# A change to a kernel

A Trainium2 kernel in raw Bass. Each change is traced through the code before it is run; then its result is given, and at the end why.

## The inputs

From the reference program:

~~~python
D_MODEL = 2048
BATCH = 1
SEQ = 512
DEPTH = 1
DEC_BATCH = 8
DEC_SEQ = 8
PAST_LEN = 512
PAGE_SIZE = 128
HEAD_DIM = 128
ATTN_HEADS = 8
DIL_GROUPS = ((128, 1), (512, 4), (2048, 16))
N_DIL = len(DIL_GROUPS)
ATTN_WIDTH = ATTN_HEADS * HEAD_DIM
QKV_WIDTH = N_DIL * ATTN_WIDTH
CHUNK = 128
GMLP_GROUPS = 8
GMLP_GROUP_DIM = 128
GMLP_WIDTH = GMLP_GROUPS * GMLP_GROUP_DIM
ROPE_THETA = 10000.0
LN_EPS = 1e-5
DN_ALPHA = float(2 * DEPTH) ** 0.25
DN_BETA = float(8 * DEPTH) ** -0.25
SPLIT_SIZES = (QKV_WIDTH, QKV_WIDTH, QKV_WIDTH, ATTN_WIDTH, GMLP_WIDTH, GMLP_WIDTH, GMLP_WIDTH, D_MODEL, D_MODEL)
SPLIT_POINTS = tuple(int(s) for s in np.cumsum(SPLIT_SIZES)[:-1])
IN_WIDTH = int(sum(SPLIT_SIZES))
kernel_name = "gated_dilated_attn_gmlp_deepnorm_step"
_drawn_inputs = setup_inputs
def setup_inputs(seed: int = 0) -> dict:
    key = jax.random.key(seed)
    ks = jax.random.split(key, 24)
    f32 = jnp.float32
    def nrm(k, shape, scale):
        return jax.random.normal(k, shape, f32) * scale
    inp = {}
    inp['x_prompt'] = nrm(ks[0], (BATCH, SEQ, D_MODEL), 1.0)
    inp['x_sample'] = nrm(ks[1], (DEC_BATCH, DEC_SEQ, D_MODEL), 1.0)
    for g, (win, _) in enumerate(DIL_GROUPS):
        keep = min(win, PAST_LEN)
        shp = (DEPTH, DEC_BATCH, keep, ATTN_HEADS, HEAD_DIM)
        inp['cache_k_w%d' % win] = nrm(ks[2 + 2 * g], shp, 1.0)
        inp['cache_v_w%d' % win] = nrm(ks[3 + 2 * g], shp, 1.0)
    inp['w_in'] = nrm(ks[8], (DEPTH, D_MODEL, IN_WIDTH), D_MODEL ** -0.5)
    inp['b_in'] = nrm(ks[9], (DEPTH, IN_WIDTH), 0.01)
    inp['w_s'] = nrm(ks[10], (DEPTH, GMLP_GROUPS, CHUNK, CHUNK), CHUNK ** -0.5)
    inp['b_s'] = 1.0 + nrm(ks[11], (DEPTH, GMLP_GROUPS, CHUNK), 0.1)
    inp['ln_v_g'] = 1.0 + nrm(ks[12], (DEPTH, GMLP_WIDTH), 0.05)
    inp['ln_v_b'] = nrm(ks[13], (DEPTH, GMLP_WIDTH), 0.02)
    inp['w_o_a'] = nrm(ks[14], (DEPTH, GMLP_WIDTH, D_MODEL), DN_BETA * GMLP_WIDTH ** -0.5)
    inp['w_o_b'] = nrm(ks[15], (DEPTH, ATTN_WIDTH, D_MODEL), DN_BETA * ATTN_WIDTH ** -0.5)
    inp['w_out'] = nrm(ks[16], (DEPTH, D_MODEL, D_MODEL), DN_BETA * D_MODEL ** -0.5)
    inp['ln_g'] = 1.0 + nrm(ks[17], (DEPTH, D_MODEL), 0.05)
    inp['ln_b'] = nrm(ks[18], (DEPTH, D_MODEL), 0.02)
    return inp
def setup_inputs(seed=0):
    import zlib
    import numpy as np
    out = dict(_drawn_inputs(seed))
    spreads = {}
    factors = {'cache_k_w128': 8.0,
     'cache_v_w128': 8.0,
     'cache_k_w512': 8.0,
     'cache_v_w512': 8.0,
     'cache_k_w2048': 8.0,
     'cache_v_w2048': 8.0,
     'b_in': 4.732,
     'b_s': 8.0,
     'ln_v_b': 2.754,
     'w_o_b': 3.869,
     'ln_b': 2.846}
    for name, (base, spread) in spreads.items():
        noise = np.random.default_rng([zlib.crc32(name.encode()), seed]).standard_normal(out[name].shape)
        drawn = base * np.exp(spread * noise) if base else spread * noise
        out[name] = __import__('jax').numpy.asarray(drawn.astype(out[name].dtype))
    for name, factor in factors.items():
        out[name] = (out[name] * factor).astype(out[name].dtype)
    return out
~~~

## The kernel

This version passes the check below. Parts that the changes do not touch are left out, as marked.

~~~python
from contextlib import ExitStack
import numpy as np
import concourse.bass as bass
from concourse import mybir
F32 = mybir.dt.float32
F32R = mybir.dt.float32r
ALU = mybir.AluOpType
ACT = mybir.ActivationFunctionType
P = 128
D = 2048
SEQ = 512
DEC_B = 8
DEC_T = 8
SAMP = DEC_B * DEC_T
TOK = SEQ + SAMP
HALF = TOK // 2
HEADS = 8
GROUPS = 3
# ... lines 19 to 30 left out
MASKED = -3.0e38
CACHED = 7 * P
NEW = GROUPS * SAMP
KEYS = 3 * P
# ... lines 35 to 51 left out
RING = 3
# ... lines 53 to 89 left out
def build(nc, x_t, x_res, near_k, ones_k, units_k, cache_v, w_in, bias_t, w_st, w8_t, b_s, ln_v_g, ln_v_b, w_o_a, w_o_b,
# ... lines 91 to 100 left out
    with ExitStack() as ctx:
        sem = lambda name: ctx.enter_context(nc.semaphore(name))
        top = 229344
        def sb(name, shape, at, dt=F32, end=top):
            assert at % 4 == 0 and at + 4 * int(np.prod(shape[1:])) <= end, (name, at)
            return nc.alloc_sbuf_tensor_at(name, list(shape), dt, offset=at)
        def row_of(at, end):
            place = [at]
            def put(name, *shape, dt=F32):
                size = -(-4 * int(np.prod(shape)) // 32) * 32
                place[0] += size
                return sb(name, (P,) + shape, place[0] - size, dt, end)
            return put
        base = 16512
        ident, bias, small = sb("ident", [P, P], base), sb("bias", [P, 136], base + 512), sb("small", [P, 32], base + 1056)
        QUAD = 4 * HK * HALF
        X1 = base + 1184
# ... lines 118 to 122 left out
        xh = [sb(f"xh{i}", [P, HK, HALF], X1 + i * QUAD, F32R) for i in range(7)]
        xl = [sb(f"xl{i}", [P, HK, HALF], X1 + (13 - i) * QUAD, F32R) for i in range(7)]
        xf = [sb(f"xf{i}", [P, HK, HALF], X1 + (13 - i) * QUAD) for i in range(7)]
        x_as = lambda i: xf[i][:]
        bufs = [sb(f"w_{n}", [P, HK, P], WT + i * 4096) for i, n in enumerate("abcde")]
        buf_a, buf_b, buf_c, buf_d, buf_e = bufs
        wph = [sb(f"wph{i}", [P, HK, P], WT + (5 + i) * 4096, F32R) for i in range(3)]
        wpl = [sb(f"wpl{i}", [P, HK, P], WT + (8 + i) * 4096, F32R) for i in range(3)]
        w_of = (buf_a, buf_c, buf_a, buf_e, buf_b, buf_c, buf_d)
        put = row_of(R, top)
        s1, s2, s3 = put("s1", HALF), put("s2", HALF), put("s3", HALF)
        stage0 = put("stage0", 2, TOK)
        xs = [sb(f"xs{i}", [P, HK, HALF], R + 3 * 1152 + 4608 + i * QUAD) for i in range(3)]
        stage = [stage0, put("stage1", 2, TOK)]
        rot = put("rot", 2, TOK)
        vsort = sb("vsort", [P, 4, P], R + 3 * 1152 + 2 * 4608)
# ... lines 139 to 141 left out
        xpre = sb("xpre", [P, HK, HALF], top - QUAD)
        raw = sb("raw", [P, RING, QB, P], WT)
        wh = sb("wh", [P, RING, QB, P], WT + RING * 2048, F32R)
        wl = sb("wl", [P, RING, QB, P], WT + 2 * RING * 2048, F32R)
        put = row_of(FREE, X2)
        HEAD_ROW = 2 * GROUPS * TOK + GROUPS * 5 * P + TOK
        qkv = put("qkv", 2, HEAD_ROW)
        qz = put("qz", TOK)
        far_1, far_2, otmp = put("far_1", 4, SAMP), put("far_2", SAMP), put("otmp", SAMP)
        psn, smask, sums = put("psn", GROUPS, SAMP), put("smask", KEYS + NEW), put("sums", P)
        GQ = GROUPS * TOK
        qT = [[qkv[:, p, g * TOK:(g + 1) * TOK] for g in range(GROUPS)] for p in range(2)]
        kT = [[qkv[:, p, GQ + g * TOK:GQ + (g + 1) * TOK] for g in range(GROUPS)] for p in range(2)]
        vN = [[qkv[:, p, 2 * GQ + g * 5 * P:2 * GQ + (g + 1) * 5 * P].rearrange("p (c d) -> p c d", c=5)
               for g in range(GROUPS)] for p in range(2)]
        zt = [qkv[:, p, HEAD_ROW - TOK:] for p in range(2)]
        put = row_of(R2, top)
        gstage = put("gstage", TOK)
        place_v = R2 + 2304
        cache = put("cache", 4, 7, P)
        vl = sb("vl", [P, 4, 7, P], place_v, F32R)
# ... lines 163 to 177 stand in the diff
        lnvg, lnvb = sb("lnvg", [P, WIDTH], FREE + 2 * QUAD), sb("lnvb", [P, WIDTH], FREE + 2 * QUAD + 4096)
        ybh, ybl = sb("ybh", [P, HEADS, TOK], X1, F32R), sb("ybl", [P, HEADS, TOK], X1 + 2 * QUAD, F32R)
        yah, yal = sb("yah", [P, HEADS, TOK], X2, F32R), sb("yal", [P, HEADS, TOK], X2 + 2 * QUAD, F32R)
        put = row_of(R2, R)
        ostage = put("ostage", 2, TOK)
        gbuf = put("gbuf", 4, TOK)
        mtmp = put("mtmp", TOK)
        xn = sb("xn", [P, 2, 5, P], X2 + 3 * QUAD)
        rstat, rmv, shift = put("rstat", 5, KB, 6), put("rmv", 5, 2), put("shift", 5)
        put = row_of(R, top)
        vn = put("vn", 5, WIDTH)
        wct, bsb, w8 = put("wct", HEADS, P), put("bsb", HEADS, P), put("w8", HEADS, SAMP)
        ym = put("ym", TOK)
        tri, tri8 = put("tri", P), put("tri8", SAMP)
        vstat, vmv = put("vstat", 5, 2, 6), put("vmv", 5, 2)
        mh, ml = sb("mh", [P, KB, TOK], X1, F32R), sb("ml", [P, KB, TOK], R, F32R)
        lng, lnb = sb("lng", [P, D], FREE), sb("lnb", [P, D], FREE + 8192)
        res = sb("res", [P, 5, D], FREE + 4 * QUAD)
        acc = ctx.enter_context(nc.psum_tensor("acc", [P, 2, 1024], F32))
        turn = ctx.enter_context(nc.psum_tensor("turn", [P, 2, 512], F32))
# ... lines 198 to 207 stand in the diff
        b_in = [sem(f"b_in_{n}") for n in "abcd"]
        b_sum, b_round, b_split, b_used = sem("b_sum"), sem("b_round"), sem("b_split"), sem("b_used")
        s_copied, c_added, acted = sem("s_copied"), sem("c_added"), sem("acted")
        roped, tg_done, v_sorted = sem("roped"), sem("tg_done"), sem("v_sorted")
        item_turned, item_read = sem("item_turned"), sem("item_read")
        s_stored, v_stored, q_stored = [sem("s_stored0"), sem("s_stored1")], [sem("v_stored0"), sem("v_stored1")], sem("q_stored")
        rest_zero, pre_in, pre_round, pre_split = sem("rest_zero"), sem("pre_in"), sem("pre_round"), sem("pre_split")
        w_loaded = [sem(f"w_loaded{i}") for i in range(RING)]
        w_round, w_split, w_used = sem("w_round"), sem("w_split"), sem("w_used")
        acc_read, g_stored = sem("acc_read"), sem("g_stored")
        head_in, consts = [sem("head_in0"), sem("head_in1")], sem("consts")
# ... lines 219 to 225 stand in the diff
        v_in = [sem(f"v_in{i}") for i in range(4)]
        v_round, v_split, ps_split, pv_used = sem("v_round"), sem("v_split"), sem("ps_split"), sem("pv_used")
        biased, expd, normed = sem("biased"), sem("expd"), sem("normed")
        y_done, y_stored, vector_done = sem("y_done"), sem("y_stored"), sem("vector_done")
        yb_in, yb_round, yb_split = sem("yb_in"), sem("yb_round"), sem("yb_split")
        gate_in, g_sig = [sem(f"gate_in{i}") for i in range(4)], sem("g_sig")
        merged, b_product = sem("merged"), sem("b_product")
        vn_in, lnv_in, tg_in, mix_in, mix_ready = sem("vn_in"), sem("lnv_in"), sem("tg_in"), sem("mix_in"), sem("mix_ready")
        v_var, v_sqrt, v_norm, gv_stored = sem("v_var"), sem("v_sqrt"), sem("v_norm"), sem("gv_stored")
        mixed_out, mixed_read = sem("mixed_out"), sem("mixed_read")
        y_mixed, y_ready, ya_round, ya_split = sem("y_mixed"), sem("y_ready"), sem("ya_round"), sem("ya_split")
        m_round, m_split = sem("m_round"), sem("m_split")
        out_read_acc, out_turned, out_read = sem("out_read_acc"), sem("out_turned"), sem("out_read")
        xn_in = [sem("xn_in0"), sem("xn_in1")]
        ln_in, o_var, o_sqrt = sem("ln_in"), sem("o_var"), sem("o_sqrt")
        o_norm_v, o_norm_p, o_stored = sem("o_norm_v"), sem("o_norm_p"), sem("o_stored")
        o_gained, o_centred = sem("o_gained"), sem("o_centred")
        o_scaled, o_stats = sem("o_scaled"), sem("o_stats")
        block = ctx.enter_context(nc.Block())
        ds = bass.ds
        def pair_cols(f, k):
# ... lines 247 to 358 left out
        def _(pool):
            pool.dma_start(ident[:], c_id).then_inc(tables_in, 16)
# ... lines 361 to 423 left out
            def load_queries(h):
                if h > 0:
                    pool.wait_ge(ones_sum, 8 * h)
# ... lines 427 to 429 left out
            def load_ones(h, b):
                if 8 * h + b >= 2:
                    pool.wait_ge(ones_sum, 8 * h + b - 1)
                pool.dma_start(ones[:, b % 2, :], ones_k[h, b]).then_inc(ones_in[b % 2], 16)
# ... lines 434 to 458 left out
            for dst, src in ((mask, c_mask), (smask, c_smask), (sums, c_sum)):
# ... lines 460 to 527 left out
            for n in range(6):
# ... lines 529 to 531 left out
                pool.tensor_tensor(t, t, lnb[0:tile_rows(c), cols], ALU.add).then_inc(o_norm_p, 1)
# ... lines 533 to 542 left out
        def _(pe):
            def product(p, j, r):
# ... lines 545 to 559 left out
                for k in range(HK):
                    if is_at(p, 0) and k in ((0, 4) if j == 0 else (0,)):
                        pe.wait_ge(x_split, j + 1 + (j > 0 or k == 4))
                    for t, (w, a) in enumerate(((wph, xh), (wph, xl), (wpl, xh))):
                        done = pe.matmul(bank, w[ring][:, k, :], a[x][:, k, :],
                                         start=(j in (0, 1, 3, 5) and k == 0 and t == 0),
                                         stop=(k == HK - 1 and t == 2), skip_group_check=True)
                done.then_inc(b_used, 1)
            def turn_item(b, parts):
                for c, src in enumerate(parts):
                    rows = src.shape[-1]
                    done = pe.transpose(turn[0:rows, b, c * P:(c + 1) * P], src, ident[:])
                done.then_inc(item_turned, 1)
# ... lines 573 to 601 left out
            def quarter(q, moving, ks, p, n, first, last):
# ... lines 603 to 605 left out
                for t, (w, low) in enumerate(((wh, False), (wh, True), (wl, False))):
                    for h in range(2):
                        done = pe.matmul(accv[p][:, h, :], w[:, q % RING, n, :], moving(k, h, low),
                                         start=(first and n == 0 and t == 0),
                                         stop=(last and n == QB - 1 and t == 2))
                if n == QB - 1:
                    done.then_inc(w_used, 1)
            def x_of(k, h, low):
                return (xl if low else xh)[((A11, A21), (A12, A22))[k // HK][h]][:, k % HK, :]
            def turn_blocks(f, name, pairs_):
                n = TURN_NAMES.index(name)
                if n % 2 == 0:
# ... lines 618 to 621 left out
                    if name == ("pt", 0, 0) and not is_at(f, 1):
                        pe.wait_ge(ps_split, 3 * (f - 1))
                for cols, src, rows, width in pairs_:
                    done = pe.transpose(turn[0:width, n % 2, cols:cols + rows], src, ident[0:rows, 0:rows])
                done.then_inc(turned, 1)
            def frame(f, par):
                def bank_free(name):
                    if not (is_at(f, 1) and name == "early"):
                        pe.wait_ge(score_read, score_no(f, name) - 1)
                def early_scores():
# ... lines 632 to 634 left out
                    for b in range(DEC_B):
                        pe.matmul(scp[0:SAMP, 0:P], qz[:, SAMP * b:SAMP * b + SAMP], near[:, b * P:(b + 1) * P],
                                  start=(b == 0), stop=(b == DEC_B - 1), skip_group_check=True)
                    for g in range(GROUPS):
                        done = pe.matmul(scp[0:SAMP, SEQ + g * SAMP:SEQ + (g + 1) * SAMP], qT[par][g][:, SEQ:TOK],
                                         kT[par][g][:, SEQ:TOK], start=True, stop=True)
                    done.then_inc(scored, 1)
                def far_scores():
                    bank_free("far")
                    pe.wait_ge(ones_sum, 8 * f)
                    pe.wait_ge(units_sum, 2 * f)
                    for j in range(4):
                        pe.matmul(scp[0:SAMP, SEQ + 32 * j:SEQ + 32 * j + 32], far_1[:, j, :], sums[:, 0:32],
                                  start=True, stop=True)
                    pe.matmul(scp[0:SAMP, SEQ + P:SEQ + 2 * P], far_2[:], sums[:], start=True, stop=True
                              ).then_inc(scored, 1)
                def prompt_scores(i):
                    bank_free(("qk", i))
                    cols = slice(i * P, (i + 1) * P)
                    pe.matmul(scp[:, 0:SEQ], qT[par][0][:, cols], kT[par][0][:, 0:SEQ], start=True, stop=True)
                    for g in (1, 2):
                        done = pe.matmul(scp[:, SEQ + (g - 1) * P:SEQ + g * P], qT[par][g][:, cols],
                                         kT[par][g][:, cols], start=True, stop=True)
                    done.then_inc(scored, 1)
                def prompt_out(i):
                    bank_free(("pv", i))
                    pe.wait_ge(turn_read, turn_no(f, ("pt", i, 1)))
                    for n in range(6):
                        g, tile = (0, n) if n < 4 else (n - 3, i)
                        done = pe.matmul(scp[:, 0:P], vN[par][g][:, tile, :], pt[:, n * P:(n + 1) * P],
                                         start=(n == 0), stop=(n == 5))
                    done.then_inc(scored, 1)
                def cached_out(b):
                    if b == 0:
                        bank_free("cached_pv")
# ... lines 670 to 680 stand in the diff
                    for g in range(GROUPS):
# ... lines 682 to 689 stand in the diff
                    nb = gate_block(f, u // 4)
                    if n == 0 and u % 4 == 0:
                        if is_at(f, 1) and u < 8:
                            pe.wait_ge(c_added, 4 * PAIRS_ALL)
                            pe.wait_ge(pre_split, 1)
                        else:
                            pe.wait_ge(acc_read, nb - 1)
                    quarter(QUARTERS * (f - 1) + u, x_of, range(QB * (u % 4), QB * (u % 4) + QB), (u // 4) % 2, n,
                            u % 4 == 0, u % 4 == 3)
                    for s in range(STEPS):
                        if part_of(f, s) != part:
                            continue
                        if s == SLOT_EARLY:
                            early_scores()
                        if s == SLOT_FAR:
                            far_scores()
                        for i in range(4):
                            if s == slot_turn_p(i):
                                pe.wait_ge(normed, 5 * (f - 1) + i + 1)
                                for half in range(2):
                                    turn_blocks(f, ("pt", i, half),
# ... lines 711 to 717 left out
                        if s == SLOT_PTS:
                            pe.wait_ge(normed, 5 * f)
                            turn_blocks(f, ("pts", 0), [(n_ * SAMP, ss[0:SAMP, n_ * P:(n_ + 1) * P], SAMP, P)
                                                        for n_ in range(3)])
                            turn_blocks(f, ("pts", 1), [(g * SAMP, ss[0:SAMP, KEYS + g * SAMP:KEYS + (g + 1) * SAMP],
# ... lines 723 to 729 left out
            def mix(g):
                if g == 0:
                    pe.wait_ge(v_norm, 5)
                    pe.wait_ge(mix_ready, 2)
                    pe.wait_ge(score_read, N_SC * HEADS)
                else:
                    pe.wait_ge(mixed_read, g)
                for c in range(4):
                    pe.matmul(scp[:, c * P:(c + 1) * P], vn[:, c, g * P:(g + 1) * P], wct[:, g, :],
                              start=True, stop=True)
                pe.matmul(scp[:, SEQ:SEQ + SAMP], vn[0:SAMP, 4, g * P:(g + 1) * P], w8[0:SAMP, g, :],
                          start=True, stop=True).then_inc(mixed_out, 1)
            def y_of(hi, lo):
                return lambda k, h, low: (lo if low else hi)[:, k, h * HALF:(h + 1) * HALF]
            def branch_block(q0, n, done, hi, lo, split):
                for v in range(2):
                    if v == 0 and q0 == Q_B and n < 2:
                        pe.wait_ge(acc_read, 2 * KB - 1 + n)
                    elif v == 0:
                        pe.wait_ge(merged, done + n - 1)
                    for i in range(QB):
                        if n == 0:
                            pe.wait_ge(split, QB * v + i + 1)
                        quarter(q0 + 2 * n + v, y_of(hi, lo), range(QB * v, QB * v + QB), n % 2, i,
# ... lines 754 to 762 left out
            def out_turn(n):
# ... lines 764 to 767 left out
                for c in range(4):
                    done = pe.transpose(turn[:, 0, c * P:(c + 1) * P], src[:, c * P:(c + 1) * P], ident[:])
                done.then_inc(out_turned, 1)
                pe.transpose(turn[0:SAMP, 1, 0:P], src[:, SEQ:TOK], ident[:]).then_inc(out_turned, 1)
# ... lines 772 to 783 left out
        def _(act):
            copy = lambda out, src: nc.scalar.activation(out, src, ACT.Copy)
            def round_product(p, j, r):
# ... lines 787 to 792 left out
                copy(wph[(r + j) % 3][:], w_of[j][:]).then_inc(b_round, 1)
            act.wait_ge(x_in[0], 16)
            copy(xh[A11][:, 0:4, :], xs[0][:, 0:4, :]).then_inc(x_round, 1)
            act.wait_ge(x_in[1], 16)
            copy(xh[A11][:, 4:8, :], xs[0][:, 4:8, :]).then_inc(x_round, 1)
            round_product(0, 0, 0)
            act.wait_ge(x_in[2], 16)
            copy(xh[A12][:], xs[1][:]).then_inc(x_round, 1)
            round_product(0, 1, 0)
            def round_operand(j):
                i = OPERAND[j]
                act.wait_ge(x_sum, {S2: 2, S1: 1, S3: 4, A22: 1, S4: 3}[i])
                copy(xh[i][:], x_as(i)).then_inc(x_round, 1)
            def evict(n, b, out, src):
                act.wait_ge(item_turned, n + 1)
                copy(out, src).then_inc(item_read, 1)
# ... lines 809 to 842 left out
            def pair(p, f, k, r, par, prev):
                b1, b2 = [bias[:, ds(c // P if isinstance(c, int) else pair_cols(0, k)[n] // P + f, 1)]
                          for n, c in enumerate(pair_cols(f, k))]
                last = is_at(f, 7) and k == HEAD_PAIRS - 1
                def put(out, j, sign, b, added):
                    act.wait_ge(b_used, PRODUCTS * p + j)
                    if not (isinstance(added, int) and added <= 0):
                        act.wait_ge(c_added, added)
                    nc.scalar.activation(out[:], bank_x, ACT.Identity, bias=b, scale=sign).then_inc(s_copied, 1)
# ... lines 852 to 869 left out
            copy(xh[A21][:], xpre[:]).then_inc(pre_round, 1)
            def rounded(q):
# ... lines 872 to 876 left out
                copy(wh[:, q % RING, :, :], raw[:, q % RING, :, :]).then_inc(w_round, 1)
# ... lines 878 to 880 left out
                rounded(q)
            after(1, PAIRS_ALL, ("uz", HEADS - 1, None), 0)
            after(2, PAIRS_ALL, ("uz", HEADS - 1, None), 0)
            def read_acc(q_end, p, n):
                act.wait_ge(w_used, q_end)
                if n > 0:
                    act.wait_ge(g_stored, 16 * n)
                else:
                    act.wait_ge(b_used, PRODUCTS * PAIRS_ALL)
                nc.scalar.activation(gstage[:].rearrange("p (h c) -> p h c", h=2), accv[p], ACT.Identity,
                                     bias=bias[:, ds(COL_GA // P + n, 1)]).then_inc(acc_read, 1)
            def frame(f, par):
                def turn_out(name):
                    n = TURN_NAMES.index(name)
                    bank = n % 2
                    act.wait_ge(turned, turn_no(f, name))
                    if name[0] == "pt":
                        i, half = name[1:]
                        if half == 0 and i > 0:
                            act.wait_ge(scored, signal_no(f, ("pv", i - 1)))
                        out, src = ((pt[:, 0:4 * P], turn[:, bank, :]) if half == 0
# ... lines 902 to 911 stand in the diff
                    copy(out, src).then_inc(turn_read, 1)
                def round_values(b):
                    slot = b % 4
                    act.wait_ge(v_in[slot], 16 * (2 * (f - 1) + b // 4 + 1))
                    if b == 0:
                        act.wait_ge(turned, turn_no(f, ("pt", 3, 1)))
                    elif b == 1:
                        act.wait_ge(scored, signal_no(f, ("pv", 3)))
                    else:
                        act.wait_ge(pv_used, 8 * (f - 1) + b - 1)
                    copy(vh[b % 2][:], cache[:, slot, :, :]).then_inc(v_round, 1)
                for part in range(PARTS):
                    u, n = divmod(part, QB)
                    q = QUARTERS * (f - 1) + u
                    if n == 0:
                        ahead(q)
                        if u % 4 == 0 and not (is_at(f, 1) and u == 0):
                            read_acc(q, (u // 4 - 1) % 2, gate_block(f, u // 4) - 1)
                    for s in range(STEPS):
                        if part_of(f, s) != part:
                            continue
                        for at, name in TURNS:
                            if at == s - 1:
# ... lines 935 to 940 left out
                        if s == SLOT_FAR + 1:
                            act.wait_ge(biased, 5 * f)
                            nc.scalar.activation(ss[0:SAMP], ss[0:SAMP], ACT.Exp, bias=small[0:SAMP, 4:5],
# ... lines 944 to 969 left out
            def round_ya(g):
                act.wait_ge(y_ready, g + 1)
                copy(yah[:, g, :], ym[:]).then_inc(ya_round, 1)
# ... lines 973 to 977 left out
            for t in range(32):
# ... lines 979 to 982 left out
                elif n > 0:
                    act.wait_ge(merged, 16 + n)
                    copy(mh[:, n - 1, :], m[:, n - 1, :]).then_inc(m_round, 1)
# ... lines 986 to 993 left out
            for n in range(16):
                for u in range(4):
# ... lines 996 to 998 left out
                    if n == 0 and u == 0:
                        act.wait_ge(merged, 32)
                        copy(mh[:, 15, :], m[:, 15, :]).then_inc(m_round, 1)
# ... lines 1002 to 1013 left out
        def _(dve):
# ... lines 1015 to 1026 left out
            def low(out, src, hi):
                return v.tensor_tensor(out, src, hi.bitcast(F32), ALU.subtract)
            def split_product(p, j, r):
                dve.wait_ge(b_round, PRODUCTS * p + j + 1)
                ring = (r + j) % 3
                low(wpl[ring][:], w_of[j][:], wph[ring][:]).then_inc(b_split, 1)
            def sum_1(p):
# ... lines 1034 to 1037 left out
                v.tensor_tensor(buf_e[:], buf_a[:], buf_b[:], ALU.add).then_inc(b_sum, 1)
            def sum_3(p):
                dve.wait_ge(b_in[3], 16 * (p + 1))
                dve.wait_ge(b_sum, 4 * p + 1)
                v.tensor_tensor(buf_b[:], buf_b[:], buf_d[:], ALU.add).then_inc(b_sum, 1)
            def sum_2(p):
                dve.wait_ge(b_split, PRODUCTS * p + 1)
                dve.wait_ge(b_sum, 4 * p + 2)
                v.tensor_tensor(buf_a[:], buf_a[:], buf_b[:], ALU.add).then_inc(b_sum, 1)
            def sum_4(p):
                dve.wait_ge(b_split, PRODUCTS * p + 2)
                dve.wait_ge(b_sum, 4 * p + 3)
                v.tensor_tensor(buf_c[:], buf_c[:], buf_a[:], ALU.add).then_inc(b_sum, 1)
            for piece in range(2):
                dve.wait_ge(x_round, piece + 1)
                ks = slice(4 * piece, 4 * piece + 4)
                low(xl[A11][:, ks, :], xs[0][:, ks, :], xh[A11][:, ks, :]).then_inc(x_split, 1)
            split_product(0, 0, 0)
            dve.wait_ge(x_round, 3)
            low(xl[A12][:], xs[1][:], xh[A12][:]).then_inc(x_split, 1)
# ... lines 1058 to 1067 left out
            v.tensor_tensor(x_as(S4), xs[1][:], x_as(S2), ALU.add).then_inc(x_sum, 1)
            v.tensor_tensor(x_as(S3), xs[0][:], xs[2][:], ALU.subtract).then_inc(x_sum, 1)
            dve.wait_ge(x_sum, 4)
            def split_operand(j):
                i = OPERAND[j]
                dve.wait_ge(x_round, j + 2)
                low(xl[i][:], x_as(i), xh[i][:]).then_inc(x_split, 1)
            def add(p, par, n, w, s, col, half, used, copied):
                dve.wait_ge(b_used, used)
                dve.wait_ge(s_copied, copied)
                v.tensor_tensor(stage[par][:, col, half * HALF:(half + 1) * HALF], w, s[:], ALU.add).then_inc(c_added, 1)
            def add_12(p, par):
                add(p, par, 4, bank_w, s2, 1, 0, PRODUCTS * p + 7, 4 * p + 2)
            def after(j, p, prev, par):
# ... lines 1082 to 1085 left out
                if kind == "qk":
                    done = 4 * (GROUPS * f + g)
                    if j == 1:
                        dve.wait_ge(c_added, 4 * p)
                        if not (is_at(f, 0) and g == 0):
                            dve.wait_ge(roped, done)
# ... lines 1092 to 1094 left out
                    if j == 3:
                        dve.wait_ge(roped, done + 2)
                        v.tensor_tensor(st[:], st[:], two(cos, whole), ALU.mult).then_inc(roped, 1)
                    if j == 4:
                        dve.wait_ge(roped, done + 3)
                        v.tensor_tensor(st[:], st[:], rot[:], ALU.add).then_inc(roped, 1)
# ... lines 1101 to 1124 left out
            def pair(p, f, k, r, par, prev):
                last = is_at(f, 7) and k == HEAD_PAIRS - 1
                for j in range(PRODUCTS):
                    if is_at(p, 0) and j < 5:
                        split_operand(j + 2)
                    if j == 5:
                        add(p, par, 2, bank_w, s3, 1, 1, PRODUCTS * p + 4, 4 * p + 3)
# ... lines 1132 to 1141 left out
                    if j == 2:
                        stage_free(f, k)
                        add(p, par, 1, bank_y, s1, 0, 0, PRODUCTS * p + 2, 4 * p + 1)
# ... lines 1145 to 1148 left out
                    if j == 6:
                        add(p, par, 3, bank_z, s1, 0, 1, PRODUCTS * p + 6, 4 * p + 4)
# ... lines 1151 to 1161 left out
            low(xl[A21][:], xpre[:], xh[A21][:]).then_inc(pre_split, 1)
            def split(q):
# ... lines 1164 to 1166 left out
                low(wl[:, q % RING, :, :], raw[:, q % RING, :, :], wh[:, q % RING, :, :]).then_inc(w_split, 1)
# ... lines 1168 to 1172 left out
            def frame(f, par):
                def spread_queries(par_, landed):
                    dve.wait_ge(head_in[par_], landed)
                    v.tensor_copy(qz[:].rearrange("p (b c) -> p b c", c=SAMP + DEC_T)[:, :, 0:DEC_T],
                                  qT[par_][0][:, SEQ:TOK].rearrange("p (b t) -> p b t", b=DEC_B)).then_inc(q_spread, 1)
                def far_ones(h, b):
# ... lines 1179 to 1183 left out
                    if 8 * h + b > 0:
                        dve.wait_ge(ones_sum, 8 * h + b)
                    keys = ones[:, b % 2, :].rearrange("p (j o x) -> p j o x", j=4, o=1).broadcast_to([P, 4, 2, P])
                    rows = qb[:, b, :, :].rearrange("p t d -> p (t d)").rearrange("p (o u x) -> p o u x", o=1, u=2)
                    links.then(v.tensor_tensor(prod[:], keys, rows.broadcast_to([P, 4, 2, P]), ALU.mult))
                    v.tensor_reduce(far_1[:, :, DEC_T * b:DEC_T * b + DEC_T],
                                    prod[:].rearrange("p j u (c d) -> p j (u c) d", d=32),
                                    mybir.AxisListType.X, ALU.add).then_inc(ones_sum, 1)
                def far_units(h, half):
# ... lines 1193 to 1196 left out
                    v.tensor_reduce(far_2[:, 32 * half:32 * half + 32], qu[:].rearrange("p b t d -> p (b t) d"),
                                    mybir.AxisListType.X, ALU.add).then_inc(units_sum, 1)
# ... lines 1199 to 1204 left out
                def masked(out, scores, add_, top_):
                    return v.tensor_tensor_reduce(out, scores, add_, SCALE, MASKED, ALU.add, ALU.max, top_)
                for part in range(PARTS):
                    u, n = divmod(part, QB)
                    if n == 0:
                        ahead(QUARTERS * (f - 1) + u)
                    if f == 1 and part == 1:
                        after(3, PAIRS_ALL, ("uz", HEADS - 1, None), 0)
                        v.memset(qz[:], 0.0).then_inc(zeroed, 1)
                    if f == 1 and part == 9:
                        dve.wait_ge(zeroed, 1)
                        spread_queries(0, 64)
                        for b in range(2):
                            far_ones(0, b)
                    for s in range(STEPS):
                        if part_of(f, s) != part:
                            continue
                        for b in range(DEC_B):
                            if s == SLOT_ONES[b] and not (b < 2 and f == HEADS):
                                far_ones(f - 1 + (b < 2), b)
                        for half in range(2):
                            if s == SLOT_UNITS[half]:
                                far_units(f - 1, half)
                        if s == SLOT_EARLY + 1:
                            if f == 1:
# ... lines 1230 to 1236 stand in the diff
                                   small[0:SAMP, 2:3]).then_inc(score_read, 1)
                        for i in range(4):
                            if s == slot_qk(i) + 1:
                                if i > 0:
                                    dve.wait_ge(turned, turn_no(f, ("pt", i - 1, 1)))
                                dve.wait_ge(scored, signal_no(f, ("qk", i)))
                                links.mark(masked(sc[:, 0:SEQ], scp[:, 0:SEQ], mask[:, (3 - i) * P:(7 - i) * P],
                                                  small[:, 16:17]))
                                masked(sc[:, SEQ:], scp[:, SEQ:SEQ + 2 * P], mask[:, 7 * P:],
                                       small[:, 17:18]).then_inc(score_read, 1)
                                links.wait()
                                dve.wait_ge(score_read, score_no(f, ("qk", i)))
                                links.then(v.tensor_tensor(small[:, 18:19], small[:, 16:17], small[:, 17:18], ALU.max))
                                negate(P, 19)
                            if s == slot_turn_p(i) - 1:
                                dve.wait_ge(expd, 5 * (f - 1) + i + 1)
                                normalise(sc[:], P, 20)
                            if s == slot_pv(i) + 1:
                                dve.wait_ge(scored, signal_no(f, ("pv", i)))
                                cols = slice(i * P, (i + 1) * P)
                                v.tensor_tensor(zt[par][:, cols], scp[:, 0:P], zt[par][:, cols], ALU.mult
                                                ).then_inc(score_read, 1)
                        if s == SLOT_FAR + 1:
                            dve.wait_ge(scored, signal_no(f, "far"))
                            masked(ss[0:SAMP, P:KEYS], scp[0:SAMP, SEQ:SEQ + 2 * P], smask[0:SAMP, P:KEYS],
                                   small[0:SAMP, 1:2]).then_inc(score_read, 1)
                            links.wait()
                            dve.wait_ge(score_read, score_no(f, "far"))
                            links.then(v.tensor_reduce(small[0:SAMP, 3:4], small[0:SAMP, 0:3],
                                                       mybir.AxisListType.X, ALU.max))
                            negate(SAMP, 4)
# ... lines 1268 to 1285 stand in the diff
                                low(vl[:, b % 4, :, :], cache[:, b % 4, :, :], vh[b % 2][:]).then_inc(v_split, 1)
                        if s == 37 and f < HEADS:
                            dve.wait_ge(scored, signal_no(f, "early"))
# ... lines 1289 to 1295 stand in the diff
                            dve.wait_ge(score_read, score_no(f, "sample_out"))
                            v.tensor_tensor(zt[par][:, SEQ:TOK], otmp[:], zt[par][:, SEQ:TOK], ALU.mult).then_inc(y_done, 1)
            frames(frame)
            def split_yb(h0, h1, src):
                dve.wait_ge(yb_round, h1)
                low(ybl[:, h0:h1, :], src, ybh[:, h0:h1, :]).then_inc(yb_split, h1 - h0)
            def statistics_v(c):
                rows = tile_rows(c)
                for h in range(2):
                    links.mark(v.bn_stats(vstat[0:rows, c, h, :], vn[0:rows, c, h * 512:(h + 1) * 512]))
            def normalise_v(c):
                rows = tile_rows(c)
                t = vn[0:rows, c, :]
                links.then(v.scalar_tensor_tensor(out=t, in0=t, scalar=vmv[0:rows, c, 0:1], in1=lnvg[0:rows, :],
                                                  op0=ALU.subtract, op1=ALU.mult))
                v.scalar_tensor_tensor(out=t, in0=t, scalar=vmv[0:rows, c, 1:2], in1=lnvb[0:rows, :],
                                       op0=ALU.mult, op1=ALU.add).then_inc(v_norm, 1)
            def mixed(g):
                dve.wait_ge(mixed_out, g + 1)
                if g > 0:
                    dve.wait_ge(ya_split, g)
                bs = bsb[:, g:g + 1, :]
                v.tensor_tensor(ym[:, 0:SEQ].rearrange("p (r c i) -> p r c i", r=4, c=4),
                                scp[:, 0:SEQ].rearrange("p (c r i) -> p r c i", c=4, r=4),
                                bs.rearrange("p o (i r) -> p r o i", r=4).broadcast_to([P, 4, 4, 32]),
                                ALU.add).then_inc(y_mixed, 1)
                v.tensor_tensor(ym[:, SEQ:TOK].rearrange("p (b t) -> p b t", b=DEC_B),
                                scp[:, SEQ:SEQ + SAMP].rearrange("p (b t) -> p b t", b=DEC_B),
                                bs[:, :, 0:DEC_T].broadcast_to([P, DEC_B, DEC_T]), ALU.add).then_inc(mixed_read, 1)
# ... lines 1325 to 1329 left out
            def split_ya(g):
                dve.wait_ge(ya_round, g + 1)
                low(yal[:, g, :], ym[:], yah[:, g, :]).then_inc(ya_split, 1)
            def merge(q0, n, count):
                dve.wait_ge(g_sig, count + n + 1)
                dve.wait_ge(w_used, q0 + 2 * n + 2)
                prod = accv[n % 2]
                g2 = gbuf[:, n % 4, :].rearrange("p (h c) -> p h c", h=2)
                if count == 0:
                    v.tensor_tensor(m[:, n, :].rearrange("p (h c) -> p h c", h=2), prod, g2,
                                    ALU.mult).then_inc(merged, 1)
                else:
                    v.tensor_tensor(mtmp[:].rearrange("p (h c) -> p h c", h=2), prod, g2,
                                    ALU.mult).then_inc(b_product, 1)
                    dve.wait_ge(b_product, n + 1)
                    v.tensor_tensor(m[:, n, :], m[:, n, :], mtmp[:], ALU.add).then_inc(merged, 1)
            def split_m(n):
                dve.wait_ge(m_round, n + 1)
                low(ml[:, n, :], m[:, n, :], mh[:, n, :]).then_inc(m_split, 1)
            for t in range(32):
# ... lines 1350 to 1362 left out
                if t == 7:
# ... lines 1364 to 1368 left out
                    v.tensor_scalar(vmv[:, :, 1], vmv[:, :, 1], LN_EPS, None, ALU.add).then_inc(v_var, 1)
# ... lines 1370 to 1393 left out
            def residual(n):
                dve.wait_ge(xn_in[n % 2], 16 * (n // 2 + 1))
                for part, (rows, c0, c1) in enumerate(((P, 0, 4), (SAMP, 4, 5))):
                    dve.wait_ge(out_turned, 2 * n + part + 1)
                    v.scalar_tensor_tensor(out=res[0:rows, c0:c1, n * P:(n + 1) * P], in0=xn[0:rows, n % 2, c0:c1, :],
                                           scalar=ALPHA, in1=turn[0:rows, part, 0:(c1 - c0) * P]
                                           .rearrange("p (c d) -> p c d", d=P),
                                           op0=ALU.mult, op1=ALU.add).then_inc(out_read, 1)
# ... lines 1402 to 1427 left out
            v.tensor_scalar(rmv[:, :, 1], rmv[:, :, 1], LN_EPS, None, ALU.add).then_inc(o_var, 1)
# ... lines 1429 to 1443 left out
            def scaled(n):
# ... lines 1445 to 1447 left out
                v.scalar_tensor_tensor(out=t, in0=t, scalar=rmv[:, c, 1:2], in1=lnb[:, cols],
                                       op0=ALU.mult, op1=ALU.add).then_inc(o_norm_v, 1)
# ... lines 1450 to 1452 left out
def tables():
    i, r = np.meshgrid(np.arange(P), np.arange(4), indexing="ij")
    prompt = (4 * i + r).T.reshape(-1)
    sample = PAST + np.tile(np.arange(DEC_T), DEC_B)
# ... lines 1457 to 1464 left out
    mask = np.where(np.concatenate(strip, 1), 0.0, MASKED).astype(np.float32)
    t = np.tile(np.arange(DEC_T), DEC_B)[:, None]
    b = np.repeat(np.arange(DEC_B), DEC_T)[:, None]
# ... lines 1468 to 1471 left out
    smask = np.zeros((P, KEYS + NEW), np.float32)
    smask[:SAMP] = np.where(np.concatenate(seen, 1), 0.0, MASKED)
    at = np.arange(P) % 32 * 4 + np.arange(P) // 32
    tri = (at[:, None] <= at[None, :]).astype(np.float32)
    tri8 = ((b == b.T) & (t <= t.T)).astype(np.float32)
    return (np.concatenate([cos, cos], 0), np.concatenate([sin, -sin], 0), mask, smask, tri, tri8,
            np.eye(P, dtype=np.float32), np.tile(np.eye(32, dtype=np.float32), (4, 4)))
def laid_out(x):
# ... lines 1480 to 1492 left out
    two = x["cache_k_w2048"][0].reshape(2, 4, 32, 2, DEC_T, HEADS, 4, 32)[:, :, :, 0]
# ... lines 1494 to 1497 left out
    at = np.arange(P) % 32 * 4 + np.arange(P) // 32
    w_s = x["w_s"][0]
    w_st = w_s[:, at][:, :, at].transpose(2, 0, 1)
# ... lines 1501 to 1507 left out
def kernel(**inputs):
# ... lines 1509 to 1517 left out
    c = [given("const_" + n, a) for n, a in zip(("cos", "sin", "mask", "smask", "tri", "tri8", "id", "sum"), tables())]
# ... lines 1519 to 1525 left out
    out = [y[:SEQ][back].reshape(1, SEQ, D), y[SEQ:SEQ + SAMP].reshape(DEC_B, DEC_T, D)]
    for g, keep in enumerate(_KEEPS):
        out += [t[:SEQ][back][SEQ - keep:, g].reshape(1, 1, keep, HEADS, P) for t in (k, v)]
    for g in range(GROUPS):
        out += [t[SEQ:SEQ + SAMP, g].reshape(1, DEC_B, DEC_T, HEADS, P) for t in (k, v)]
    out.append(got["out_gv"].reshape(1, DEC_B, DEC_T, WIDTH))
    return tuple(np.ascontiguousarray(a) for a in out)
~~~

## The check

Each version is built for the chip and then run in the instruction-level simulator with its race detector on. The run must end, and the outputs must be finite and agree with the reference within bounds. A version can fail by a data race, a semaphore race, a deadlock, NaN or inf, wrong values, a read of memory that it has not written, or a refusal by the build. The simulator fills memory that was never written with NaN and refuses most reads of bytes that still belong to an earlier tile.

## Change 1, to the kernel above

~~~diff
--- before.py
+++ after.py
@@ -163,15 +163,16 @@
         near = put("near", DEC_B * P)
         qb = put("qb", DEC_B, DEC_T, 32)
         qu, units = put("qu", 4, DEC_T, 32), put("units", 4, DEC_T, 32)
-        ones, prod = put("ones", 2, 4 * P), put("prod", 4, 2, P)
+        ones = put("ones", 2, 4 * P)
+        place_prod = place_v + (28 + 8 + 16 + 8 + 8 + 8) * P * 4
+        prod, osm = put("prod", 4, 2, P), sb("osm", [2 * DEC_T, 8 * P], place_prod)
         place_s = place_v + (28 + 56) * P * 4
         vh = [put("vh0", 7, P, dt=F32R), put("vh1", 7, P, dt=F32R)]
         sc = sb("sc", [P, 6 * P], place_s)
         pt = sb("pt", [P, 6 * P], place_s + CACHED * 4)
-        place_m = place_s + 2 * CACHED * 4
-        ss, psl = put("ss", KEYS + NEW), put("psl", 7 * SAMP + 4, dt=F32R)
-        osm = sb("osm", [DEC_T, 8 * P], place_m)
-        psh, mask = put("psh", 7 * SAMP + 4, dt=F32R), put("mask", 9 * P)
+        ss, ps = put("ss", KEYS + NEW), put("ps", 7 * 2 * SAMP + 16, dt=F32R)
+        mask = put("mask", 9 * P)
+        fold = sb("fold", [2 * DEC_T, DEC_T], base + 1184 - 32)
         m = sb("m", [P, KB, TOK], FREE)
         yb_raw = sb("yb_raw", [P, HEADS - 1, TOK], FREE)
         tg = sb("tg", [P, HEADS, TOK], FREE + 4 * QUAD)
@@ -198,10 +199,11 @@
         scp = ctx.enter_context(nc.psum_tensor("scp", [P, 1024], F32))
         accv = [acc[:, p, :].rearrange("p (h c) -> p h c", h=2)[:, :, 0:HALF] for p in range(2)]
         bank_x, bank_y, bank_w, bank_z = (accv[0][:, 0, :], accv[0][:, 1, :], accv[1][:, 0, :], accv[1][:, 1, :])
-        by_unit = lambda t: t[:, SAMP:SAMP + 136].rearrange("p (u w) -> p u w", w=68)[:, :, 0:SAMP].rearrange(
-            "p u (b x) -> p u b x", x=8)[:, :, :, 0:4]
-        by_class = lambda t: t[:, 3 * SAMP:3 * SAMP + 260].rearrange("p (c w) -> p c w", w=65)[:, :, 0:SAMP].rearrange(
-            "p c (k x) -> p c k x", x=4)[:, :, :, 0]
+        by_batch = lambda low: ps[:, 0:P].rearrange("p (b x) -> p b x", x=16)[:, :, 8 * low:8 * low + 8]
+        by_unit = lambda low: ps[:, P + 8 * low:P + 8 * low + 264].rearrange("p (u w) -> p u w", w=132)[:, :, 0:P].rearrange(
+            "p u (b x) -> p u b x", x=16)[:, :, :, 0:4]
+        by_class = lambda low: ps[:, 3 * P + 8 * low:3 * P + 8 * low + 516].rearrange("p (c w) -> p c w", w=129)[
+            :, :, 0:P].rearrange("p c (b k x) -> p c b k x", k=4, x=4)[:, :, :, 0:2, 0]
         x_in = [sem(f"x_in{i}") for i in range(5)]
         x_sum, x_round, x_split = sem("x_sum"), sem("x_round"), sem("x_split")
         tables_in, rope_in = sem("tables_in"), sem("rope_in")
@@ -219,7 +221,7 @@
         near_in, q_in = sem("near_in"), sem("q_in")
         ones_in, units_in = [sem("ones_in0"), sem("ones_in1")], sem("units_in")
         ones_sum, units_sum, far_ready = sem("ones_sum"), sem("units_sum"), sem("far_ready")
-        ps_round, ps_zero = sem("ps_round"), sem("ps_zero")
+        ps_round = sem("ps_round")
         q_spread, zeroed = sem("q_spread"), sem("zeroed")
         turned, turn_read = sem("turned"), sem("turn_read")
         scored, score_read = sem("scored"), sem("score_read")
@@ -670,11 +672,10 @@
                         pe.wait_ge(ps_split, 3 * f)
                     pe.wait_ge(v_split, 8 * (f - 1) + b + 1)
                     for n in range(7):
-                        hi, lo = vh[b % 2][:, n, :], vl[:, b % 4, n, :]
-                        at = n * SAMP + DEC_T * b
-                        for t, (p, val) in enumerate(((psh, hi), (psh, lo), (psl, hi))):
-                            done = pe.matmul(scp[0:DEC_T, b * P:(b + 1) * P], p[:, at:at + DEC_T], val,
-                                             start=(n == 0 and t == 0), stop=(n == 6 and t == 2))
+                        at = 2 * (n * SAMP + DEC_T * b)
+                        for t, val in enumerate((vh[b % 2][:, n, :], vl[:, b % 4, n, :])):
+                            done = pe.matmul(scp[0:2 * DEC_T, b * P:(b + 1) * P], ps[:, at:at + 2 * DEC_T], val,
+                                             start=(n == 0 and t == 0), stop=(n == 6 and t == 1))
                     done.then_inc(pv_used, 1)
                 def sample_out():
                     bank_free("sample_out")
@@ -682,8 +683,8 @@
                         pe.matmul(scp[:, SEQ:SEQ + SAMP], vN[par][g][0:SAMP, 4, :], psn[0:SAMP, g, :],
                                   start=(g == 0), stop=(g == GROUPS - 1))
                     for b in range(DEC_B):
-                        done = pe.transpose(scp[:, DEC_T * b:DEC_T * (b + 1)], osm[:, b * P:(b + 1) * P],
-                                            ident[0:DEC_T, 0:DEC_T])
+                        done = pe.matmul(scp[:, DEC_T * b:DEC_T * (b + 1)], osm[:, b * P:(b + 1) * P], fold[:],
+                                         start=True, stop=True)
                     done.then_inc(scored, 1)
                 for part in range(PARTS):
                     u, n = divmod(part, QB)
@@ -902,10 +903,10 @@
                                     else (pt[:, 4 * P:6 * P], turn[:, bank, 0:2 * P]))
                     elif name == ("pts", 0):
                         probs = turn[:, bank, :]
-                        copy(psh[:, 0:SAMP], probs[:, 0:SAMP]).then_inc(ps_round, 1)
-                        copy(by_class(psh), probs[:, SAMP:2 * SAMP].rearrange("p (k c) -> p c k", c=4)
+                        copy(by_batch(0), probs[:, 0:SAMP].rearrange("p (b t) -> p b t", t=8)).then_inc(ps_round, 1)
+                        copy(by_class(0), probs[:, SAMP:2 * SAMP].rearrange("p (b k c) -> p c b k", k=2, c=4)
                              ).then_inc(ps_round, 1)
-                        out = by_unit(psh)
+                        out = by_unit(0)
                         src = probs[:, 2 * SAMP:3 * SAMP].rearrange("p (b u r) -> p u b r", u=2, r=4)
                     else:
                         out, src = psn[0:SAMP], turn[0:SAMP, bank, 0:NEW].rearrange("p (n c) -> p n c", n=GROUPS)
@@ -1230,7 +1231,9 @@
                                 dve.wait_ge(consts, 48)
                                 for n_ in range(2):
                                     dve.wait_ge(v_stored[n_], 16 * (VA_PAIRS + (2 - n_) * HEADS))
-                                v.memset(psh[:].bitcast(F32), 0.0).then_inc(zeroed, 1)
+                                v.memset(ps[:].bitcast(F32), 0.0).then_inc(zeroed, 1)
+                                v.tensor_tensor(fold[:], ident[0:2 * DEC_T, 0:DEC_T], ident[0:2 * DEC_T, DEC_T:2 * DEC_T],
+                                                ALU.add).then_inc(zeroed, 1)
                             dve.wait_ge(scored, signal_no(f, "early"))
                             links.mark(masked(ss[0:SAMP, 0:P], scp[0:SAMP, 0:P], smask[0:SAMP, 0:P], small[0:SAMP, 0:1]))
                             masked(ss[0:SAMP, KEYS:], scp[0:SAMP, SEQ:SEQ + NEW], smask[0:SAMP, KEYS:],
@@ -1268,18 +1271,17 @@
                         if s == SLOT_FAR + 3:
                             dve.wait_ge(expd, 5 * f)
                             normalise(ss[0:SAMP], SAMP, 5)
-                            v.memset(psl[:].bitcast(F32), 0.0).then_inc(ps_zero, 1)
                         if s == SLOT_PTS + 1:
                             b0 = TURN_NAMES.index(("pts", 0)) % 2
                             dve.wait_ge(turn_read, turn_no(f, ("pts", 1)))
                             dve.wait_ge(ps_round, 2 * f)
-                            dve.wait_ge(ps_zero, f)
                             probs = turn[:, b0, :]
-                            low(psl[:, 0:SAMP], probs[:, 0:SAMP], psh[:, 0:SAMP]).then_inc(ps_split, 1)
-                            low(by_class(psl), probs[:, SAMP:2 * SAMP].rearrange("p (k c) -> p c k", c=4),
-                                by_class(psh)).then_inc(ps_split, 1)
-                            low(by_unit(psl), probs[:, 2 * SAMP:3 * SAMP].rearrange("p (b u r) -> p u b r", u=2, r=4),
-                                by_unit(psh)).then_inc(ps_split, 1)
+                            low(by_batch(1), probs[:, 0:SAMP].rearrange("p (b t) -> p b t", t=8),
+                                by_batch(0)).then_inc(ps_split, 1)
+                            low(by_class(1), probs[:, SAMP:2 * SAMP].rearrange("p (b k c) -> p c b k", k=2, c=4),
+                                by_class(0)).then_inc(ps_split, 1)
+                            low(by_unit(1), probs[:, 2 * SAMP:3 * SAMP].rearrange("p (b u r) -> p u b r", u=2, r=4),
+                                by_unit(0)).then_inc(ps_split, 1)
                         for b in range(DEC_B):
                             if s == SLOT_VS[b]:
                                 dve.wait_ge(v_round, 8 * (f - 1) + b + 1)
@@ -1289,7 +1291,8 @@
                             spread_queries(1 - par, 64 * (f // 2 + 1))
                         if s == 39:
                             dve.wait_ge(pv_used, 8 * f)
-                            v.tensor_copy(osm[:], scp[0:DEC_T, :]).then_inc(score_read, 1)
+                            dve.wait_ge(ones_sum, 8 * f + (2 if f < HEADS else 0))
+                            v.tensor_copy(osm[:], scp[0:2 * DEC_T, :]).then_inc(score_read, 1)
                             dve.wait_ge(scored, signal_no(f, "sample_out"))
                             links.then(v.tensor_copy(otmp[:], scp[:, SEQ:SEQ + SAMP]))
                             v.tensor_tensor(otmp[:], otmp[:], scp[:, 0:SAMP], ALU.add).then_inc(score_read, 1)
~~~

### Trace

1. Hunks in order.
- Allocation: `osm` becomes [16, 1024] at `place_prod`, `psh` and `psl` become one `ps` of 7·2·64+16 = 912 columns, `fold` [16, 8] is placed at base+1152.
- Views: `by_batch`, `by_unit`, `by_class` take `low` and address `ps`.
- Semaphore `ps_zero` goes.
- `cached_out`: two matmuls per n, with 16 stationary columns, into `scp[0:16]`.
- `sample_out`: matmul of `osm` with `fold` replaces the transpose.
- ACT `("pts", 0)`: three copies through the new views.
- DVE, f == 1: memset of `ps`, then `fold` is built; two increments of `zeroed`.
- DVE: the per-frame `psl` memset and its wait go; three `low` calls use the views.
- DVE, s == 39: new wait on `ones_sum`; the copy takes 16 rows.

2. Addresses. Starting at `place_v`, `cache` takes 28P floats, `near` 8P, `qb` 16P, `qu` 8P, `units` 8P and `ones` 8P. The sum is 76P, so `place_prod` is exactly the start of `prod`. `prod` is 8P = 4096 bytes and `osm` is 1024 floats = 4096 bytes, so `osm` lies on `prod` alone and ends at 84P, where `place_s` begins. `ss` still starts at place_s + 14P. The old pair took 2 × 1824 bytes after padding; `ps` takes 3648. `mask` therefore does not move, and space is unchanged.

3. Does `fold` hit live bytes? `small` runs from base+1056 to base+1184, so `fold` is `small[:, 24:32]` on 16 partitions. The printed uses of `small` are columns 0 to about 7 and 16 to about 21 (`normalise(sc[:], P, 20)`). The body of `normalise` is left out; nothing printed reaches column 24.

4. Layout of `ps`. PE reads `at = 2 * (n * SAMP + DEC_T * b)`, or 128n + 16b: eight high columns, then eight low.
- `by_batch(low)` gives 16b + 8·low + t, matching n = 0.
- `by_unit(low)` gives 128 + 8·low + 132u + 16b + r. For u = 0 that is block n = 1, t = r; for u = 1 it is 256 + 16b + 4 + r, so n = 2, t = 4 + r. The old 64 + 68u + 8b + r held the same t.
- `by_class(low)` gives 384 + 8·low + 129c + 16b + 4k, hence n = 3 + c and t = c + 4k. The old column 192 + 65c + 4(2b + k) agrees.
The slices end at 400 and 908 for low = 1, inside 912. The sources `(b k c) -> p c b k` with k = 2, c = 4 index t = 4k + c, also agreeing.

5. Are the untouched columns zero? Unit and class blocks are written only at fixed positions, the same each frame. One memset suffices, so dropping the per-frame one changes no value. The bitcast memset keeps the previous form.

6. Arithmetic. Rows 0–7 of `scp[0:16]` collect high × (vh + vl); rows 8–15 collect low × (vh + vl). `start` is at n = 0, t = 0 and `stop` at n = 6, t = 1. Each batch finishes before the next opens in its bank; by the Trainium skill's PSUM page `first_mm` clears bits, not data, so completed columns survive. `fold[k, t]` is 1 where t equals k or k − 8, so `osm.T @ fold` adds the two halves and yields [128, 8] as the transpose did. The extra low × low term only improves accuracy. Contraction is 16 on both operands, both F32 starting at partition 0.

7. Operand legality. `low` reads one PSUM source and one SBUF source; the views have three free dimensions, as `by_unit` already had. The `fold` addition reads two slices of `ident`, both starting in quadrant 0. All of this suits the engines.

8. Has `ident` landed for DVE, and `fold` for PE? The `fold` build comes after waits on `v_stored`, and those stores follow transposes that use `ident`. PE reads `fold` only after `bank_free("sample_out")`, whose `score_read` comes from DVE's later copy into `osm`, many synchronised DVE steps after `fold` in frame 1. `zeroed` rises 1, 2, 3 in DVE order, so a threshold of 2 would still mean the memset.

9. `ps` ordering. ACT writes it after `turned`, which needs `normed` from DVE instructions well after the memset. DVE `low` waits on `turn_read` and `ps_round` 2f. PE still waits on `ps_split` 3f. Against the previous frame, DVE has waited on `pv_used` 8f at s == 39, and ACT writes only after a later PE transpose. Does the memset now touch older bytes too soon? The old `psl` half is cleared earlier than before, but behind the `consts` and `v_stored` waits that guarded its neighbour `psh`. What earlier tile lay in that half depends on unprinted base constants.

10. `osm` against `prod`. Initially `far_ones` runs twice. Frame 1 runs b = 2..7 of head 0 and b = 0, 1 of head 1: 10 = 8·1 + 2. Frame 4 reaches 34. Frame 8 skips b < 2 and ends at 64. `dve.wait_ge(ones_sum, 8 * f + (2 if f < HEADS else 0))` equals each total, so the last `tensor_reduce` of `prod` has finished before `osm` is written. Could it hang? Only if `SLOT_ONES` for b < 2 lay after step 39; those constants are left out. The `far_ones` loop stands before the s == 39 block in the same step, so a slot up to 39 serves.

11. Next use of `prod`: DVE waits on `scored` for `sample_out` directly after the copy, so PE has read `osm` before frame f+1 multiplies into `prod`. After frame 8, `vn` may cover these bytes; its load's wait is left out. No printed line shows it starting before `sample_out`.

12. PSUM: `osm` reads both `scp` banks after `pv_used` 8f. `sample_out` writes them after `bank_free`, keeping the previous score count: one increment for the copy, one for `otmp`.

13. The riskiest new access is the `osm` write over `prod`, closed on one side by the exact `ones_sum` wait and on the other by the `scored` wait. Residual risk sits in unprinted slots and in the reload of that area. The forecast is a pass.

Verdict before the run: it passes the check (chance of passing: 77 in 100).

### Result

The version passed the check. It also gave the right result on a Trainium2 chip.

## Why change 1 passed

A near version failed with a data race:

~~~text
RaceCondition: Single-core race (core 0)
WRITE(osm_120) without proper synchronization with prior op READ(prod_119) which is DVE instruction #1001, but this WRITE is only synchronized with DVE instructions through #1000.
Prior Instruction I-21651 : DVE TensorReduce wait:S[vector_done]>=27 out=[dt.float32@far_1_105_set+8:[[256, 128], [64, 4], [1, 8]]] in=[dt.float32@prod_119_set:[[1024, 128], [32, 32], [1, 32]]] op=AluOpType.add axis=AxisListType.X  update:S[ones_sum]++1
Current Instruction I-21653 : DVE TensorCopy wait:S[pv_used]>=8 out=[dt.float32@osm_120_set:[[1024, 16], [1, 1024]]] in=[dt.float32@scp_set:[[1024, 16], [1, 1024]]]  update:S[score_read]++1
~~~

From that version to this one:

~~~diff
--- before.py
+++ after.py
@@ -1292,4 +1292,5 @@
                         if s == 39:
                             dve.wait_ge(pv_used, 8 * f)
+                            dve.wait_ge(ones_sum, 8 * f + (2 if f < HEADS else 0))
                             v.tensor_copy(osm[:], scp[0:2 * DEC_T, :]).then_inc(score_read, 1)
                             dve.wait_ge(scored, signal_no(f, "sample_out"))
~~~

The weakest place is the new home of `osm`. It sits at `place_prod`: 28+8+16+8+8+8 = 76 blocks of P floats above `place_v`, exactly where `prod` begins. Both take 4096 bytes per partition, so `osm` overlays `prod` alone. Earlier it lay at `place_m`, over `ss` and part of `psl`, and needed no wait on `ones_sum`.

The near version lacked `dve.wait_ge(ones_sum, 8 * f + (2 if f < HEADS else 0))`. Its message names the pair: I-21651, the `TensorReduce` that reads `prod` (DVE #1001), and I-21653, the copy into `osm`, synchronised only through #1000. The copy's `pv_used` wait counts PE work and says nothing of that reduce.

The reduce writes `far_1` from offset 8, so it is b = 1, and `pv_used>=8` places it in frame 1. It is the tenth `far_ones`: two at part 9, six for head 0, two for head 1. The added wait asks for 8·1+2 = 10, the increment of that very reduce. At f = 8 the total is 64.

Afterwards the wait on `scored` for `sample_out` holds DVE until PE has read `osm`, before `prod` is written again.

The rule comes from the message: queue order alone does not order two DVE instructions for the checker. The Trainium skill's VectorE page measures a stale read after a write; it does not measure this write after a read. The near version on a chip: not run.

The trace in hindsight. The forecast was right. Step 10 decided it: the waited value equals the number of `far_ones` reductions issued, 10 in frame 1, 34 in frame 4, 64 in frame 8. Step 11 closed the other direction through `scored`. One detail of step 7 is false without consequence: `by_batch` has two free dimensions, and only `by_unit` and `by_class` have three.

Step 3 rested on the left-out body of `normalise`, step 9 on unprinted base constants, step 10 on the unprinted `SLOT_ONES`, and step 11 on the left-out load of `vn`. The simulator pass settles the deadlock doubt of step 10, and shows no race or wrong value from the others in that run.

To carry over. When a scratch tile moves onto bytes that another tile of the same VectorE queue reads, check for a wait on the completion count of the last such read, recounted per frame including work issued ahead for the next head, and for a wait that holds the next overwrite.
